# A change to a kernel

A Trainium2 kernel in raw Bass. Each change is traced through the code before it is run; then its result is given, and at the end why.

## The inputs

From the reference program:

~~~python
D_MODEL = 1024
BATCH = 1
SEQ = 512
DEPTH = 2
DEC_BATCH = 8
DEC_SEQ = 4
PAST_LEN = 512
PAGE_SIZE = 128
N_MIXERS = 2
N_ATTN_LAYERS = (DEPTH + 1) // 2
N_REC_LAYERS = DEPTH // 2
N_HEADS = 16
HEAD_DIM = D_MODEL // N_HEADS
KV_GROUPS = 2
HEADS_PER_GROUP = N_HEADS // KV_GROUPS
CMP_BLOCK = 32
CMP_STRIDE = 16
CMP_HIDDEN = 256
SEL_BLOCK = 64
SEL_TOPK = 16
WINDOW = 512
Q_BLOCK = 64
NSA_Q_COLS = N_HEADS * HEAD_DIM
NSA_KV_COLS = 6 * KV_GROUPS * HEAD_DIM
NSA_IN_COLS = NSA_Q_COLS + NSA_KV_COLS + 3 * N_HEADS
ATTN_SCALE = HEAD_DIM ** -0.5
FORCE_SCORE = 1e6
NEG_INF = -1e30
D_RNN = D_MODEL
RG_BLOCKS = 4
RG_BLOCK_DIM = D_RNN // RG_BLOCKS
RG_CONV = 4
RG_C = 8.0
D_FF = 3 * D_MODEL
FFN_CONV = 3
D_PLE = 256
ALPHA = (2 * DEPTH) ** 0.25
BETA = (8 * DEPTH) ** -0.25
LN_EPS = 1e-5
kernel_name = 'nsa_rglru_convffn_hybrid_step'
~~~

The reference program's inputs, by name, type and shape:

~~~text
x_prompt: float32 [1, 512, 1024]
x_sample: float32 [8, 4, 1024]
cache_nsa_kv: float32 [1, 40, 128, 4, 2, 64]
cache_nsa_win: float32 [1, 8, 512, 2, 2, 64]
state_rglru_h: float32 [1, 8, 1024]
state_rglru_conv: float32 [1, 8, 3, 1024]
state_ffn_conv: float32 [2, 8, 2, 6144]
page_table: int32 [8, 4]
p_prompt: float32 [2, 1, 512, 256]
p_sample: float32 [2, 8, 4, 256]
nsa_w_in: float32 [1, 1024, 1840]
nsa_w_out: float32 [1, 1024, 1024]
nsa_cmp_pe: float32 [1, 2, 32, 64]
nsa_cmp_w1: float32 [1, 2, 32, 64, 256]
nsa_cmp_b1: float32 [1, 2, 256]
nsa_cmp_w2: float32 [1, 2, 256, 64]
rg_w_in: float32 [1, 1024, 2048]
rg_conv_w: float32 [1, 4, 1024]
rg_conv_b: float32 [1, 1024]
rg_gate_a_w: float32 [1, 4, 256, 256]
rg_gate_a_b: float32 [1, 1024]
rg_gate_x_w: float32 [1, 4, 256, 256]
rg_gate_x_b: float32 [1, 1024]
rg_lambda: float32 [1, 1024]
rg_w_out: float32 [1, 1024, 1024]
ffn_w_up: float32 [2, 1024, 6144]
ffn_conv_w: float32 [2, 3, 6144]
ffn_conv_b: float32 [2, 6144]
ffn_w_down: float32 [2, 3072, 1024]
ln_mix_g: float32 [2, 1024]
ln_mix_b: float32 [2, 1024]
ln_ffn_g: float32 [2, 1024]
ln_ffn_b: float32 [2, 1024]
ple_w_proj: float32 [2, 256, 1024]
ple_w_gate: float32 [2, 1024, 1024]
~~~

## The kernel

This version passes the check below. Parts that the changes do not touch are left out, as marked.

~~~python
from contextlib import ExitStack
import numpy as np
import concourse.bass as bass
from concourse import mybir
F32 = mybir.dt.float32
F32R = mybir.dt.float32r
BF16 = mybir.dt.bfloat16
I32 = mybir.dt.int32
ALU = mybir.AluOpType
ACT = mybir.ActivationFunctionType
AX_X = mybir.AxisListType.X
P = 128
D = 1024
KT = D // P
SEQ = 512
NB, NS = 8, 4
HALF = 272
# ... lines 18 to 31 left out
CH = KT * P
# ... lines 33 to 67 left out
RAWS, SLOTS, AHEAD = 2, 4, 3
# ... lines 69 to 83 left out
def build(nc, a, outs):
    ctx = ExitStack()
    with ctx:
# ... lines 87 to 91 left out
        RING_AT = nc.sbuf_base
        RAW_AT = RING_AT - 4 * RAWS * CH
# ... lines 94 to 96 left out
        X_AT = nc.sbuf_base
        GL_AT = X_AT - 4 * OPW
# ... lines 99 to 101 left out
        IDENT, ONES = sb("IDENT", P), sb("ONES", P)
# ... lines 103 to 105 left out
        SMALL = sb("SMALL", 512)
# ... lines 107 to 111 left out
        def over(name, base, col, cols):
            return nc.alloc_sbuf_tensor_at(name, [P, cols], F32R, offset=base + 4 * col)[:, :]
        PS = ctx.enter_context(nc.psum_tensor("PS", [P, 8, 512], F32))
        def carve(at, sizes):
            views = []
            for n in sizes:
                views.append(ARENA[:, at:at + n])
                at += n
            assert at <= NA, (at, NA)
            return views, at
        sizes = [8192, 1024, 192, 256, 256, 192, 16, 128, 2048, 1024, 1024, 1024]
        (CACHE, VM, KS, QS, KC, GT, GS, _, KT4, KR, XPR, VH_), at = carve(0, sizes)
        (W2, AT, HS, HPR, GTC), _ = carve(at, [256, 578, 1024, 128, TOK])
        at_kcz, at_kt4 = sum(sizes[:7]), sum(sizes[:8])
        KKH = over("KKH", RAW_AT, 0, 2048).rearrange("p (g k) -> p g k", g=2)
        KKL = over("KKL", ARENA_AT, at_kt4 + 2048, 2048).rearrange("p (g k) -> p g k", g=2)
        VH, VL = over("VH", ARENA_AT, at_kt4 + 4096, 1024), over("VL", ARENA_AT, at_kt4 + 1024, 1024)
        SC, ZERO = KT4[:, 0:512], SMALL[:, 499:500]
        VCZ = over("VCZ", ARENA_AT, at_kt4 + 512, 512)
        KCD = over("KCD", ARENA_AT, at_kcz, 128).rearrange("p (x g c) -> p x g c", x=2, g=2)
        (PB,), _ = carve(at, [2048])
        QF = X[:, 0:NJ * SEQ].rearrange("p (j t) -> p j t", j=NJ)
        QS2 = [t[:, 0:NJ * SEQ].rearrange("p (j t) -> p j t", j=NJ) for t in (GH, GL)]
        PCH = [GH[:, 4096:4608], over("PCH1", ARENA_AT, at + 2048, 512)]
        PCL = [[GL[:, 4096:4352], GL[:, 4352:4608]], [over("PCL1", X_AT, 4096, 256), XH[:, 4352:4608]]]
        def shares(name, base, col, kts):
            return over(name, base, col, 2 * kts * 512).rearrange("p (r k q) -> p r k q", r=2, k=kts)
        PTSH = [shares("PTSH0", RING_AT, 4096, 2), shares("PTSH1", RING_AT, 0, 4)]
        PTSL = [shares("PTSL0", RING_AT, 6144, 2), shares("PTSL1", X_AT, 0, 4)]
# ... lines 141 to 146 stand in the diff
        OS2 = [VH_[:, 0:P], VH_[:, P:2 * P]]
        OTMP = VH_[:, 512:704]
        PTM2 = [KT4[:, 1024 + 384 * e:1408 + 384 * e].rearrange("p (r q) -> p r q", r=3) for e in range(2)]
        PMS2 = [KT4[:, 512 * e:512 * e + 512] for e in range(2)]
        (PP, SQ, RS, LT, PRAW), at_ln = carve(0, [KT * TOK, 2 * TOK, TOK, 2 * TOK, 2 * TOK])
        (EXT, CV, G1, PR, ST, CS), _ = carve(at_ln, [4 * U, 4 * U, U, TOK, 48 * 16, 48 * 18])
        (MP, XS2, DELTA), _ = carve(16160, [TOK, TOK, TOK])
        SQ8 = [PP[:, k * TOK:(k + 1) * TOK] for k in range(KT)]
        EV = (SQ[:, 0:TOK], SQ[:, TOK:2 * TOK])
        XSUM_ = LT[:, TOK:2 * TOK]
        (REC, RR, VV, REXT, RCV, RTM, LAST), _ = carve(0, [KT * TOK, KT * TOK, KT * TOK, 2 * UR, UR, 2 * TOK, 8 * 36])
        def t3(ap, n=KT):
            return ap.rearrange("p (k t) -> p k t", k=n)
        X3, PP3, REC3, RR3, VV3 = t3(X[:, :]), t3(PP), t3(REC), t3(RR), t3(VV)
        XH3, XL3 = t3(XH[:, 0:KT * TOK]), t3(XL[:, 0:KT * TOK])
        GH3, GL3 = t3(GH[:, 0:KT * TOK]), t3(GL[:, 0:KT * TOK])
        OPERANDS = ((XH, XL, XH3, XL3), (GH, GL, GH3, GL3))
        def with_params(buf):
            return buf[:, 0:KT * 2 * DW].rearrange("p (k h t) -> p k h t", k=KT, h=2)
        def par(name, k=0, n=1):
            return PAR[:, PCOL[name] + k:PCOL[name] + k + n]
        def half(ap, h):
            return ap[:, h * HALF:(h + 1) * HALF]
        def halves(ap):
            return ap.rearrange("p (h t) -> p h t", h=2)
        def cached(op, b, gg):
            at = op[:, :].rearrange("p (m c) -> p m c", m=8)[:, :, gg * 256 + 32 * b:gg * 256 + 32 * b + 32]
            return at.rearrange("p m (n c) -> p n m c", n=PAGES)
# ... lines 175 to 198 left out
        hid_sum, hid_ready, w2_done, w2_took = sem("hid_sum"), sem("hid_ready"), sem("w2_done"), sem("w2_took")
# ... lines 200 to 202 left out
        s_done, negmax_ready, p_ready = sem("s_done"), sem("negmax_ready"), sem("p_ready")
        c_ready = sem("c_ready")
        pt_done, pt_act, pt_dve, pv_done = sem("pt_done"), sem("pt_act"), sem("pt_dve"), sem("pv_done")
        o_ready, ot_done, ot_hi, ot_lo = sem("o_ready"), sem("ot_done"), sem("ot_hi"), sem("ot_lo")
        mean_done, sq_ready, var_done = sem("mean_done"), sem("sq_ready"), sem("var_done")
        shift_done, shift_took, d_ready = sem("shift_done"), sem("shift_took"), sem("d_ready")
        delta_ready, x_biased = sem("delta_ready"), sem("x_biased")
        dg_hi, dg_lo, gb_ready, ev_ready = sem("dg_hi"), sem("dg_lo"), sem("gb_ready"), sem("ev_ready")
        r0_ready, n_ready = sem("r0_ready"), sem("n_ready")
        v_ready, xs_ready, pair_ready = sem("v_ready"), sem("xs_ready"), sem("pair_ready")
        ext_free, old_in, tap0_done, gelu_done = (sem("ext_free"), sem("old_in"),
                                                                      sem("tap0_done"), sem("gelu_done"))
        prod_done = sem("prod_done")
        ph_ready, pl_ready = sem("ph_ready"), sem("pl_ready")
        y_ready = sem("y_ready")
        rec_ready, m_ready, lam_ready, sp_ready = sem("rec_ready"), sem("m_ready"), sem("lam_ready"), sem("sp_ready")
        sig_ready, a_ready, sqrt_ready, h_ready = (sem("sig_ready"), sem("a_ready"), sem("sqrt_ready"),
                                                          sem("h_ready"))
        IN_COUNT = {name: 8 * n for n, name in enumerate(("x", "ln1_0", "x1", "ln1_1"))}
        MID_COUNT = {"ffn0": 1, "ln2_0": 25, "rec": 33, "gated": 41, "ffn1": 49, "ln2_1": 73}
        XS_PER_LN, FUSED = 8, 3
        PROD0 = (2, 2 + 24 + 8 + 2)
        GATED0 = 26
        EXT0 = (4, 4 + 48 + 4)
        def group(n):
            m = (n % 8) // 2
            return (3 - n // 8 if n % 2 else n // 8), 4 * (m // 2), m % 2
# ... lines 230 to 235 stand in the diff
        CMP_SCORES_AT = {4 * 6 + 1: 2, 4 * 7 + 1: 3}
        CMP_TRANS_AT = {1: 0, 4 * 1 + 1: 1, 4 * 7 + 1: 2, 4 * 8 + 1: 3}
        CMP_MASK_AT = {2: 1, 4 * 6 + 1: 2, 4 * 7 + 1: 3}
        CMP_SCALE_AT = {3: 1, 4 * 6 + 2: 2, 4 * 7 + 2: 3}
        FIRST_BLOCK, CMP_BLOCK_AT = [], {}
        n_blocks = 0
        for u in range(64):
            FIRST_BLOCK.append(n_blocks)
            n_blocks += 1 if narrow(u) else 2
            if u in CMP_TRANS_AT:
                CMP_BLOCK_AT[CMP_TRANS_AT[u]] = n_blocks
                n_blocks += 1
        FIRST_BLOCK += [n_blocks + v for v in range(5)]
        def blocks_done(u):
            return FIRST_BLOCK[u] + (1 if narrow(u) else 2)
        def scores_of(u, r=None):
            w = P * (unit(u)[0] + 1)
            if narrow(u):
                both = PS[:, 2 * (u % 2), 0:2 * w].rearrange("p (r k) -> p r k", r=2)
            else:
                both = PS[:, 2 * (u % 2):2 * (u % 2) + 2, 0:w]
            return both if r is None else both[:, r, :]
        def sums_of(n):
# ... lines 259 to 264 left out
        def side_by_side(dst, u, r):
            at = dst[:, :, 0:unit(u)[0] + 1, (u % 4) * P:(u % 4 + 1) * P]
            return at if r is None else at[:, r]
        def block_of(u, r, m):
            w = P * (unit(u)[0] + 1)
            if r is None:
# ... lines 271 to 284 left out
        def maxima(v):
            at = 208 + 24 * (v % 2)
            return SMALL[:, at:at + 3], SMALL[:, at + 4:at + 6], SMALL[:, at + 8:at + 13], SMALL[:, at + 16:at + 19]
# ... lines 288 to 295 left out
        def wait_taken(eng, o, t=None):
            who, n = taken(o)
            if t is None:
# ... lines 299 to 305 left out
        def dyn(n, t, k):
            return n if t is None else k * t + n
# ... lines 308 to 368 left out
        def _(pool):
# ... lines 370 to 378 left out
            chain.did(g.memset(IDENT[:, :], 0.0))
# ... lines 380 to 385 left out
            chain.did(g.affine_select(out=IDENT[:, :], in_=IDENT[:, :], compare_op=ALU.not_equal, fill=1.0, base=0,
# ... lines 387 to 390 left out
            chain.did(g.affine_select(out=before, in_=before, compare_op=ALU.is_ge, fill=NEG, base=0,
                                      pattern=[[-1, P]], channel_multiplier=1))
            cm = CMASK[:, :].rearrange("p (i c) -> p i c", i=4)
            chain.did(g.affine_select(out=cm, in_=cm, compare_op=ALU.is_ge, fill=NEG, base=-31,
                                      pattern=[[P, 4], [-16, 32]], channel_multiplier=1))
            chain.did(g.affine_select(out=SMALL[:, 0:1], in_=SMALL[:, 0:1], compare_op=ALU.is_ge, fill=0.0, base=-31,
                                      pattern=[[0, 1]], channel_multiplier=1))
            chain.sync()
            chain.did(g.tensor_copy(DIAG[:, :], IDENT[:, :]))
# ... lines 400 to 405 left out
            for kv in range(2):
                pool.wait_ge(act_took, kv + 1)
                for gg in range(2):
                    for pr in range(2):
                        src = KR[gg * 64:gg * 64 + 64, kv * 512 + pr * 256:kv * 512 + pr * 256 + 256]
                        dst = XPR[pr * 64:pr * 64 + 64, kv * 512 + gg * 256:kv * 512 + gg * 256 + 256]
# ... lines 412 to 416 left out
            pool.wait_ge(act_took, 7)
            gsc = a["gate_scratch"]
            with nc.allow_non_contiguous_dma(reason="48 gates per sampled token, 4 bytes each"):
                for h in range(2):
                    for bs in range(4 * NS):
                        rows = gsc[h].rearrange("(b j s) r -> b s j r", b=4, j=NJ)[bs // NS, bs % NS]
                        pool.dma_start(rows, GTC[0:48, h * HALF + HP + bs:h * HALF + HP + bs + 1]).then_inc(gate_dma, 16)
            pool.wait_ge(gate_dma, 16 * 32)
            for h in range(2):
                pool.dma_start(GS[:, h * 6:h * 6 + 6], gsc[h]).then_inc(gate_dma, 16)
            def load_cache(hb):
                for bb in range(4):
                    b = 4 * hb + bb
                    for n in range(PAGES):
                        pg = pool.value_load(PAGE[0:1, b * PAGES + n:b * PAGES + n + 1], min_val=0,
                                             max_val=a["cache_sel"].shape[0] // P - 1)
                        pool.dma_start(kept(hb, 0)[:, bb, n, :], a["cache_sel"][bass.ds(pg * P, P), :])\
                            .then_inc(cache_landed[hb], 16)
            pool.wait_ge(cs_lo, 4)
            load_cache(0)
            for bb in range(4):
                pool.dma_start(CACHE[:, 4096 + bb * 1024:4096 + (bb + 1) * 1024], a["cache_win"][bb])\
                    .then_inc(cache_landed[0], 16)
# ... lines 440 to 453 stand in the diff
            load_cache(1)
            pool.wait_ge(pv_done, 16)
            pool.dma_start(X[:, :], a["x"]).then_inc(x_back, 16)
            g.memset(SMALL[:, 502:503], 0.0).then_inc(phase_end, 1)
            def tail(layer, ph):
                base_a = taken(O0[f"ffn{layer}"])[1] - 1
                at_phase(pool, ph)
                pool.dma_start(ST[:, :], a["ffn_state"][layer]).then_inc(st_landed, 16)
                pool.dma_start(PRAW[:, :], a["p"][layer]).then_inc(p_landed, 16)
                pool.wait_ge(st_landed, 16 * (layer + 1))
                nb = 48 * layer
                for t in range(3):
                    for n in range(16):
                        f = (n // 2) if n % 2 == 0 else 24 + n // 2
                        e = EXT[:, (n % 4) * U:(n % 4 + 1) * U]
                        es = e[:, 2 + SEQ:U].rearrange("p (b c) -> p b c", b=NB)
                        cv = CV[:, (n % 4) * U:(n % 4) * U + UO]
                        pool.wait_ge(ext_free, 16 * t + (nb + 4 * layer + n + 1))
                        g.tensor_copy(CWS[:, 4 * (n % 4):4 * (n % 4) + 4],
                                      par(f"conv{layer}", 32 * t + 4 * f, 4)).then_inc(pool_chain, 1)
                        g.tensor_copy(es[:, :, 0:2], ST[:, 128 * t + 16 * f:128 * t + 16 * f + 16]
                                      .rearrange("p (b c) -> p b c", b=NB)).then_inc(old_in, 1)
                        pool.wait_ge(act_took, 16 * t + (base_a + n + 1))
# ... lines 477 to 501 left out
        def _(act):
# ... lines 503 to 530 left out
            for n in range(15):
# ... lines 532 to 538 left out
                elif n < 6:
                    at = {2: 0, 3: 2, 4: 1, 5: 3}[n] * SEQ
                    chain.did(s.activation(KT4[:, at:at + SEQ].rearrange("p (h t) -> p h t", h=2),
# ... lines 542 to 566 left out
            def q_hi(at):
                for j in range(at, at + 4, 2):
# ... lines 569 to 571 left out
            for n in range(8):
# ... lines 573 to 581 left out
                else:
# ... lines 583 to 586 left out
                    chain.did(s.activation(hs, hs, ACT.Gelu_apprx_tanh, bias=bt))
                    s.activation(hp, hp, ACT.Gelu_apprx_tanh, bias=bt).then_inc(hid_ready, 1)
# ... lines 589 to 606 left out
                            s.activation(KKH[64 * x:64 * x + 64, gg, :], KT4[64 * gg:64 * gg + 64, 0:1024],
                                         ACT.Copy).then_inc(qk_hi, 1)
                    act.wait_ge(tr_done, 2)
                    for r in (32, 64):
                        ins = s.activation(VM[r:r + 4, :].rearrange("p (h c) -> p h c", h=2), PS[r:r + 4, 4:6, :], ACT.Copy)
                        if r == 32:
                            chain.did(ins)
                    ins.then_inc(tr_took, 1)
            def compressed_values():
                act.wait_ge(w2_done, 2)
                act.wait_ge(vcz_clear, 1)
                for r in range(4):
                    ins = s.activation(VCZ[32 * r:32 * r + 32, 64 * r:64 * r + 64],
                                       PS[32 * r:32 * r + 32, 5, 64 * (r % 2):64 * (r % 2) + 64], ACT.Copy)
                    if r < 3:
                        chain.did(ins)
                ins.then_inc(w2_took, 1)
            def compressed_sampled():
                vm = VM[0:32, :].rearrange("p (h c) -> p h c", h=2)
                chain.did(s.activation(vm[:, 0, :], PS[0:32, 1, :], ACT.Copy))
                s.activation(vm[:, 1, :], PS[0:32, 3, :], ACT.Copy).then_inc(w2_took, 1)
                act.wait_ge(w2_took, 3)
                s.activation(SMALL[:, 509:510], SMALL[:, 1:2], ACT.Copy).then_inc(phase_end, 1)
            P4 = PB.rearrange("p (u r k) -> p u r k", u=2, r=2)
# ... lines 631 to 644 stand in the diff
            def cmp_exp(c):
                act.wait_ge(sc_masked, c + 1)
                s.activation(SC, SC, ACT.Exp).then_inc(pc_ready, 1)
            def cmp_hi_part(c):
                m = CMP_BLOCK_AT[c]
                act.wait_ge(pt_done, m + 1)
                s.activation(PCH[c % 2], PS[:, 4 + m % 2, :], ACT.Copy).then_inc(pt_act, 1)
            def out_hi(n):
                act.wait_ge(pv_done, n + 1)
                s.activation(heads_of(XH3, n), sums_of(n), ACT.Copy).then_inc(ot_hi, 1)
            cmp_exp(0)
            compressed_values()
# ... lines 657 to 662 stand in the diff
                    out_hi(n - 2)
                for m, r in blocks_of(u):
                    act.wait_ge(pt_done, m + 1)
# ... lines 666 to 673 stand in the diff
            out_hi(15)
            def sample_exps(v):
                u = 64 + v
                nm, _, sm, _ = maxima(v)
                act.wait_ge(negmax_ready, u + 1)
                act.wait_ge(pt_done, blocks_done(62 + v) if v < 2 else transposed(u - 1))
                for r in range(2):
                    chain.did(s.activation(P4[:, u % 2, r, :], PS[:, 2 * (u % 2) + r, :], ACT.Exp,
                                           bias=nm[:, 1 + r:2 + r], accum_out=sm[:, 1 + r:2 + r]))
                    reg = fresh(PMS2[v % 2], r + 1)
                    chain.did(s.activation(reg, reg, ACT.Exp, bias=nm[:, 1 + r:2 + r], accum_out=sm[:, 3 + r:4 + r]))
                reg = fresh(PMS2[v % 2], 0, 32)
                s.activation(reg, reg, ACT.Exp, bias=nm[:, 0:1], accum_out=sm[:, 0:1]).then_inc(p_ready, 1)
            def sample_copy(v):
                act.wait_ge(pt_done, transposed(65 + v))
                if v >= 2:
                    act.wait_ge(pv_done, 16 + v - 1)
                s.activation(PT2[v % 2][:, 1, :], PS[:, 5, :], ACT.Copy).then_inc(pt_act, 1)
            def sample_out_hi(hb):
                act.wait_ge(ot_done, hb + 1)
                xo = XH3[:, :, hb * HALF + HP:(hb + 1) * HALF].rearrange("p j (b s) -> p b j s", b=4)
                s.activation(xo, sample_out(hb).rearrange("p (b j s) -> p b j s", b=4, j=NJ), ACT.Copy).then_inc(ot_hi, 1)
            sample_exps(0)
            sample_exps(1)
# ... lines 698 to 712 left out
            def centred(idx, o0, layer=None):
                def part(k):
# ... lines 715 to 718 left out
                    if layer is not None:
# ... lines 720 to 740 left out
            def normal_hi(idx, k, outh, sem_h, bias):
                act.wait_ge(n_ready, 8 * idx + k + 1)
                s.activation(outh[:, k, :], X3[:, k, :], ACT.Identity, bias=bias).then_inc(sem_h, 1)
            def tail(layer):
# ... lines 745 to 748 left out
                base = O0[f"ffn{layer}"]
                nb = 48 * layer
                def tap_source(m):
                    n, o = m % 16, base + 24 * (m // 16) + m % 16
# ... lines 753 to 756 left out
                    if m < EARLY:
                        act.wait_ge(ev_ready, EARLY * layer + m + 1)
                        src, bias = halves(EV[m % 2]), SMALL[:, 401 + 2 * m:402 + 2 * m]
                    else:
                        src, bias = banks(o), ZERO
                    s.activation(e[:, 2:2 + SEQ].rearrange("p (h t) -> p h t", h=2), src[:, :, 0:HP], ACT.Identity, bias=bias)\
                        .then_inc(act_chain, 1)
                    s.activation(es[:, :, :, 2:6], src[:, :, HP:HALF].rearrange("p h (b s) -> p h b s", b=4),
                                 ACT.Identity, bias=bias).then_inc(act_took, 1)
# ... lines 766 to 774 left out
                splits.after(base)
# ... lines 776 to 778 left out
                splits.after(base + 1)
# ... lines 780 to 783 left out
                splits.after(base + 2)
                tap_source(3)
                splits.after(base + 3)
                for t in range(3):
                    for n in range(16):
# ... lines 789 to 791 left out
                        splits.after(base + 24 * t + n)
# ... lines 793 to 796 left out
                        if t == 0 and n >= 8:
                            k = n - 8
                            act.wait_ge(in_lo, IN_COUNT[f"ln1_{layer}"] + k + 1)
                            s.activation(X3[:, k, :], X3[:, k, :], ACT.Identity, bias=par(f"ln_mb{layer}", k)).then_inc(x_biased, 1)
                    if t < 2:
                        for n in range(8):
                            act.wait_ge(tile_done, base + 24 * t + 16 + n + 1)
                            splits.after(base + 24 * t + 16 + n)
# ... lines 805 to 808 left out
                centred(idx, base + 64)
# ... lines 810 to 843 left out
            s.activation(SMALL[:, 40:48], SMALL[:, 40:48], ACT.Exp, scale=-1.0).then_inc(sp_ready, 1)
# ... lines 845 to 860 left out
            for n in range(8):
                o = O0["rgate"] + 2 * n
                act.wait_ge(tile_done, o + 1)
                s.activation(halves(RR3[:, n, :]), banks(o), ACT.Sigmoid, bias=par("ga_b", n)).then_inc(act_took, 1)
# ... lines 865 to 867 left out
                s.activation(halves(RTM[:, (n % 2) * TOK:(n % 2 + 1) * TOK]), banks(o + 1), ACT.Sigmoid,
                             bias=par("gx_b", n)).then_inc(act_took, 1)
# ... lines 870 to 873 left out
            for n in range(8):
                s.activation(RR3[:, n, :], RR3[:, n, :], ACT.Exp, scale=SMALL[:, 48 + n:49 + n]).then_inc(a_ready, 1)
# ... lines 876 to 893 left out
        def _(dve):
# ... lines 895 to 943 left out
            def q_lo(at):
                for j in range(at, at + 4, 2):
# ... lines 946 to 950 left out
            def cmp_mask(c):
                i = CMP_BLOCKS[c]
                dve.wait_ge(sc_done, c + 1)
                if c:
                    dve.wait_ge(pt_done, CMP_BLOCK_AT[c - 1] + 1)
# ... lines 956 to 963 left out
            for n in range(8):
# ... lines 965 to 967 left out
                if n % 2:
                    dve.wait_ge(tile_done, o + 1)
                    dve.wait_ge(act_took, taken(o - 1)[1])
                    if n == 5:
                        dve.wait_ge(w2_done, 1)
# ... lines 973 to 1005 left out
                if n == 5:
                    dve.wait_ge(qk_hi, 4)
                    for gg in range(2):
                        rows = slice(64 * gg, 64 * gg + 64)
                        for x in range(2):
                            sub_lo(KKL[64 * x:64 * x + 64, gg, :], KT4[rows, 0:1024], KKH[rows, gg, :], qk_lo)
                    dve.wait_ge(qk_lo, 17)
                    v.tensor_copy(VCZ, ZERO.to_broadcast([P, 512])).then_inc(vcz_clear, 1)
            def compressed_values():
                dve.wait_ge(w2_took, 2)
                for r in range(4):
                    v.tensor_tensor(VCZ[32 * r:32 * r + 32, 256 + 64 * r:320 + 64 * r],
                                    PS[32 * r:32 * r + 32, 5, 64 * (r % 2):64 * (r % 2) + 64],
                                    VCZ[32 * r:32 * r + 32, 64 * r:64 * r + 64].bitcast(F32), ALU.subtract).then_inc(qk_lo, 1)
            g0 = GT[:, 0:48].rearrange("p (h r) -> p h r", r=3)[:, :, 0:1]
            dve.wait_ge(dve_took, 4)
            chain.did(v.tensor_scalar(g0, g0, SMALL[:, 0:1], None, ALU.mult))
            v.memset(SMALL[:, 6:7], 0.0).then_inc(phase_end, 1)
            SCL = SMALL[:, 168:174]
            P4 = PB.rearrange("p (u r k) -> p u r k", u=2, r=2)
            def neg_max(u):
                dve.wait_ge(s_done, u + 1)
                nm = SMALL[:, 16 + 2 * (u % 2):18 + 2 * (u % 2)]
                v.tensor_reduce(nm, scores_of(u), AX_X, ALU.max, negate=True)\
# ... lines 1030 to 1037 stand in the diff
                sm = SMALL[:, 192:208]
                chain.did(v.tensor_reduce(sm, sc3, AX_X, ALU.add))
                chain.sync()
                chain.did(v.reciprocal(sm, sm))
                chain.sync()
                chain.did(v.tensor_tensor(sm, sm, GT[:, 48 * i:48 * i + 48].rearrange("p (h r) -> p h r", r=3)[:, :, 0],
                                          ALU.mult))
                chain.sync()
                v.tensor_tensor(sc3, sc3, sm.unsqueeze(2).to_broadcast([P, 16, 32]), ALU.mult).then_inc(pc_scaled, 1)
            def cmp_lo_part(c):
                m = CMP_BLOCK_AT[c]
                dve.wait_ge(pt_act, m + 1)
                for jq in range(2):
                    cols = slice(256 * jq, 256 * jq + 256)
                    ins = v.tensor_tensor(PCL[c % 2][jq], PS[:, 4 + m % 2, cols], PCH[c % 2][:, cols].bitcast(F32),
                                          ALU.subtract)
                    if jq == 0:
                        chain.did(ins)
                ins.then_inc(pt_dve, 1)
            def out_lo(n):
                dve.wait_ge(ot_hi, n + 1)
                sub_lo(heads_of(XL3, n), sums_of(n), heads_of(XH3, n), ot_lo)
            neg_max(0)
            neg_max(1)
            chain.sync()
            cmp_scale(0)
# ... lines 1064 to 1082 stand in the diff
                    cmp_scale(CMP_SCALE_AT[u])
            out_lo(14)
            out_lo(15)
            for e in range(2):
                chain.did(v.memset(PMS2[e], 0.0))
            chain.sync()
            def sample_max(x):
                u = 64 + x
                nm, nm2, _, _ = maxima(x)
                pms, mb = PMS2[x % 2], small_scores(x)
                dve.wait_ge(s_done, u + 1)
                if x >= 2:
                    dve.wait_ge(pt_done, transposed(u - 1))
                w0 = PS[:, 2 * (u % 2) + 1, 0:4]
                chain.did(v.tensor_tensor(w0, w0, SMASK[:, 4:8], ALU.add))
                chain.did(v.tensor_copy(pms[:, 0:32], mb[:, 0:32]))
                for r in (1, 2):
                    chain.did(v.tensor_tensor(fresh(pms, r), mb[:, 32 * r:32 * r + 4], SMASK[:, 0:4], ALU.add))
                chain.sync()
                chain.did(v.memset(pms[:, NC:NC + 1], NEG))
                chain.did(v.tensor_reduce(nm[:, 1:3], PS[:, 2 * (u % 2):2 * (u % 2) + 2, :], AX_X, ALU.max, negate=True))
                chain.did(v.tensor_reduce(nm2, pms[:, 160:480].rearrange("p (r c) -> p r c", r=2)[:, :, 0:4], AX_X, ALU.max,
                                          negate=True))
                chain.sync()
                chain.did(v.tensor_reduce(nm[:, 0:1], pms[:, 0:32], AX_X, ALU.max, negate=True))
                v.tensor_tensor(nm[:, 1:3], nm[:, 1:3], nm2, ALU.min).then_inc(negmax_ready, 1)
            def sample_copy(x):
                dve.wait_ge(pt_done, transposed(65 + x))
# ... lines 1111 to 1114 left out
            def sample_scales(x):
# ... lines 1116 to 1119 left out
                chain.did(v.reciprocal(sc, sums[:, 0:3]))
# ... lines 1121 to 1171 left out
            def param_columns(layer):
                bh, bl = OPERANDS[1 - layer][0:2]
                for i, name in enumerate(("ln_mg", "ln_mb")):
                    col = lambda t: with_params(t)[:, :, :, HALF + i:HALF + i + 1].rearrange("p k h t -> p k (h t)")
                    src = par(f"{name}{layer}", 0, KT).unsqueeze(2).to_broadcast([P, KT, 2])
                    chain.did(v.tensor_copy(col(bh), src))
                    chain.sync()
                    v.tensor_tensor(col(bl), src, col(bh).bitcast(F32), ALU.subtract).then_inc(gb_ready, 1)
            def centred(idx, o0, scale, layer=None):
# ... lines 1181 to 1199 left out
                def lo(k):
                    if layer is not None:
# ... lines 1202 to 1255 left out
            def lo_part(k, outh, outl, sem_h, h0, sem_l, idx, bias):
                dve.wait_ge(sem_h, h0 + k + 1)
                dve.wait_ge(n_ready, 8 * idx + k + 1)
                v.scalar_tensor_tensor(out=outl[:, k, :], in0=X3[:, k, :], scalar=bias, in1=outh[:, k, :].bitcast(F32),
# ... lines 1260 to 1262 left out
            def tail(layer):
# ... lines 1264 to 1266 left out
                base = O0[f"ffn{layer}"]
# ... lines 1268 to 1274 left out
                def early(n):
                    o = base + n
# ... lines 1277 to 1297 left out
                splits.after(base)
# ... lines 1299 to 1308 left out
                splits.after(base + 1)
# ... lines 1310 to 1312 left out
                splits.after(base + 2)
                splits.after(base + 3)
# ... lines 1315 to 1337 left out
                for t in range(3):
                    for n in range(16):
                        taps(16 * t + n)
                        if t or n >= EARLY:
                            splits.after(base + 24 * t + n)
                        if n % 2 == 1:
                            product(8 * t + n // 2)
                    if t < 2:
                        for n in range(8):
                            dve.wait_ge(x_biased, KT * layer + n + 1)
                            residual(base + 24 * t + 16 + n, n, 1.0 if t else ALPHA)
                            splits.after(base + 24 * t + 16 + n)
# ... lines 1350 to 1352 left out
                centred(idx, base + 64, 1.0)
# ... lines 1354 to 1419 left out
            chain.did(v.reciprocal(q, q))
# ... lines 1421 to 1526 left out
        def _(pe):
            mm, tr = nc.tensor.matmul, nc.tensor.transpose
            def wt(ring, c, k):
                at = (c % SLOTS) * CH + k * P
                return ring[:, at:at + P]
            def chunk_ready(c, t=None):
                pe.wait_ge(lo_ready, dyn(c + 1, t, 24))
            def tile(o, c, ks, xh, xl, x0, rows=P, t=None, each=None, width=HALF):
# ... lines 1535 to 1538 left out
                for n, k in enumerate(ks):
                    if each:
                        each(n)
                    for w, parts in ((wt(HI, c, k), (xh, xl)), (wt(LO, c, k), (xh,))):
                        for x in parts:
                            for h in range(2):
                                first = n == 0 and w is not None and x is xh and parts[-1] is xl
# ... lines 1546 to 1559 left out
            for n in range(8):
# ... lines 1561 to 1567 left out
                for m in range(8):
                    for w, parts in ((wt(HI, c, m), (h_, l_)), (wt(LO, c, m), (h_,))):
                        for x in parts:
                            first, last = m == 0 and x is h_ and len(parts) == 2, m == 7 and len(parts) == 1
# ... lines 1572 to 1575 left out
                if n == 3:
# ... lines 1577 to 1586 left out
                    ins.then_inc(w2_done, 1)
                    pe.wait_ge(consts_ready, 1)
                    for i in range(4):
                        c0 = (i // 2) * HALF + P * (i % 2)
                        tr(PS[:, 5, 64 + 48 * i:112 + 48 * i], GTC[0:48, c0:c0 + P], IDENT[0:48, 0:48])
                    for r in range(2):
                        for kt in range(4):
                            ins = tr(PS[:, 6 + r, kt * P:(kt + 1) * P],
                                     KT4[:, (2 + r) * SEQ + kt * P:(2 + r) * SEQ + (kt + 1) * P], IDENT[:, :])
                    ins.then_inc(tr_done, 1)
                if n == 4:
                    pe.wait_ge(w2_took, 1)
                    pe.wait_ge(qk_lo, 8)
                    for row, tl in ((32, 3), (64, 5)):
                        for b in range(NB):
                            ins = mm(PS[row:row + 4, 4 + b // 4, (b % 4) * P:(b % 4 + 1) * P],
                                     KS[:, tl * 32 + 4 * b:tl * 32 + 4 * b + 4], IDENT[:, :], start=True, stop=True)
# ... lines 1604 to 1610 left out
            def compressed():
# ... lines 1612 to 1619 left out
                for r in range(4):
                    for gg in range(2):
                        for hh in range(2):
                            ins = mm(PS[32 * r:32 * r + 32, 5, gg * HD:gg * HD + HD],
                                     HPR[:, hh * 64 + gg * 32:hh * 64 + gg * 32 + 32],
                                     W2[:, 128 + hh * 64:128 + hh * 64 + 64], start=hh == 0, stop=hh == 1)
                ins.then_inc(w2_done, 1)
            P4 = PB.rearrange("p (u r k) -> p u r k", u=2, r=2)
            def scores(u):
                i, j, gg = unit(u)
                w = P * (i + 1)
                q = QS2[gg][:, j, i * P:(i + 1) * P]
                at = scores_of(u)
                if u >= 2:
                    pe.wait_ge(p_ready, u - 1)
                for r in (slice(0, 2),) if narrow(u) else (0, 1):
                    k4 = lambda t: t[:, gg, :].rearrange("p (r k) -> p r k", r=2)[:, r, 0:w]
                    mask = DMASK[:, :].unsqueeze(1).to_broadcast([P, 2, P]) if narrow(u) else DMASK[:, :]
                    mm(at[:, r, :], q, k4(KKH), start=True, stop=False)
                    mm(at[:, r, :], q, k4(KKL), start=False, stop=False)
                    ins = mm(at[:, r, w - P:w], DIAG[:, :], mask, start=False, stop=True)
                ins.then_inc(s_done, 1)
            def trans(u, r, m):
                for x, rr in enumerate((0, 1) if r is None else (r,)):
# ... lines 1644 to 1650 stand in the diff
                pe.wait_ge(pc_scaled, c + 1)
                pe.wait_ge(pt_dve, m - 1)
                for n in range(4):
                    ins = tr(PS[:, 4 + m % 2, n * P:(n + 1) * P], SC[:, n * P:(n + 1) * P], IDENT[:, :])
                ins.then_inc(pt_done, 1)
            def cmp_values(n):
                c = 2 * (n // 8) + n % 2
                if n == 0:
                    pe.wait_ge(qk_lo, 21)
                pe.wait_ge(pt_dve, CMP_BLOCK_AT[c] + 1)
                if n >= 2:
                    pe.wait_ge(ot_lo, n - 1)
                if n in (6, 7):
                    pe.wait_ge(sc_masked, n - 3)
                jq = group(n)[1] // 4
                at = PS[:, 6 + n % 2, :].rearrange("p (b e t) -> p b e t", b=2, e=2)
                hi, lo = PCH[c % 2][:, 256 * jq:256 * jq + 256], PCL[c % 2][jq]
                for e in range(2):
                    for m, (v0, pc) in enumerate(((0, hi), (256, hi), (0, lo))):
                        mm(at[:, :, e, :], VCZ[:, v0 + P * e:v0 + P * e + P],
                           pc.rearrange("p (b t) -> p b t", b=2), start=m == 0 and e == 0, stop=False)
            def values(n, quarter):
                at = PS[:, 6 + n % 2, :]
                blocks = [(r, kt) for r in range(2) for kt in range(group(n)[0] + 1)]
                lo, hi = len(blocks) * quarter // 4, len(blocks) * (quarter + 1) // 4
                if quarter == 0:
                    pe.wait_ge(pt_dve, blocks_done(4 * n + 3))
                for x in range(lo, hi):
                    r, kt = blocks[x]
                    vs = slice(r * SEQ + kt * P, r * SEQ + kt * P + P)
                    for m, (vv, pt) in enumerate(((VH, PTSH[n % 2]), (VL, PTSH[n % 2]), (VH, PTSL[n % 2]))):
                        ins = mm(at, vv[:, vs], pt[:, r, kt, :], start=False, stop=x == len(blocks) - 1 and m == 2)
# ... lines 1683 to 1696 left out
            def other_scores(x):
# ... lines 1698 to 1703 left out
                for r in range(2):
                    for bb in range(4):
                        at = (2 + 2 * r) * 32 + 4 * (4 * hb + bb)
                        ins = mm(small_scores(x)[32 * bb:32 * bb + 32, 32 * (r + 1):32 * (r + 1) + 4], query(hb, gg, bb),
                                 KS[rows, at:at + 4], start=True, stop=True)
                ins.then_inc(s_done, 1)
            def sample_trans(x):
# ... lines 1711 to 1714 left out
                for r in range(2):
                    for kt in range(4):
                        tr(PS[:, 4 + r, kt * P:(kt + 1) * P], P4[:, u % 2, r, kt * P:(kt + 1) * P], IDENT[:, :])
                for r in range(3):
                    ins = tr(probs_t()[:, r, :], PMS2[x % 2][:, P * r:P * r + 96], IDENT[:, :])
                ins.then_inc(pt_done, 1)
            def sample_values(x):
                hb, gg = x // 2, x % 2
                pe.wait_ge(pt_act, transposed(65 + x))
                pe.wait_ge(pt_dve, transposed(65 + x))
                pe.wait_ge(negmax_ready, 66 if x == 0 else 68)
                pe.wait_ge(o_ready, x)
                ptm = PTM2[x % 2]
                seqs = [(slice(32 * bb, 32 * bb + 32), slice((4 * hb + bb) * P + gg * HD, (4 * hb + bb) * P + gg * HD + HD))
                        for bb in range(4)]
                for r in range(3):
                    for out, cols in seqs:
                        ins = mm(cached_sums(x)[out, r, :], ptm[0:96, r, out], VM[0:96, cols], start=True, stop=r == 0)
                    if r:
                        for n in range(PAGES):
                            for bb, (out, cols) in enumerate(seqs):
                                ins = mm(cached_sums(x)[out, r, :], PT2[x % 2][:, r - 1, n * P + 32 * bb:n * P + 32 * bb + 32],
                                         kept(hb, r - 1)[:, bb, n, P + gg * HD:P + gg * HD + HD], start=False, stop=n == PAGES - 1)
                ins.then_inc(pv_done, 1)
            def sample_turn(hb):
                pe.wait_ge(o_ready, 2 * hb + 2)
                tr(sample_out(hb), OS2[hb], IDENT[:, :]).then_inc(ot_done, 1)
            compressed()
            pe.wait_ge(qk_hi, 4)
            pe.wait_ge(qk_lo, 17)
# ... lines 1745 to 1756 stand in the diff
                        pe.wait_ge(pt_dve, m - 1)
                    trans(u, r, m).then_inc(pt_done, 1)
                if u in CMP_TRANS_AT:
                    cmp_trans(CMP_TRANS_AT[u])
                if n:
                    values(n - 1, u % 4)
                if u in CMP_SCORES_AT:
                    pe.wait_ge(ot_lo, n - 1)
                    cmp_scores(CMP_SCORES_AT[u])
                if u % 4 == 3:
                    cmp_values(n)
            cached_scores(0)
            for quarter in range(4):
                values(15, quarter)
            pe.wait_ge(ot_lo, 15)
            other_scores(0)
            pe.wait_ge(ot_lo, 16)
            other_scores(1)
            sample_trans(0)
            sample_values(0)
            sample_trans(1)
            cached_scores(1)
            pe.wait_ge(pt_dve, transposed(66))
# ... lines 1780 to 1819 left out
            def tail(layer):
                ah, al, ah3, al3 = OPERANDS[layer]
                bh, bl, bh3, bl3 = OPERANDS[1 - layer]
                base, c0 = O0[f"ffn{layer}"], C0[f"ffn{layer}"]
                in0, mid0 = IN_COUNT[f"ln1_{layer}"], MID_COUNT[f"ffn{layer}"]
                pe.wait_ge(gb_ready, 2 * layer + 2)
                for t in range(3):
                    for n in range(16):
                        m = 24 * t + n
                        if m < EARLY:
                            tile(base + m, c0 + m, range(KT), with_params(bh), with_params(bl), 0, width=DW,
                                 each=(lambda k: beside_first(layer, k)) if n == 0 else None)
                        else:
                            tile(base + m, c0 + m, range(KT), ah3, al3, 0,
                                 each=(lambda k: pe.wait_ge(in_lo, in0 + k + 1)) if m == EARLY else None)
                    for n in range(8):
                        m = 24 * t + 16 + n
                        tile(base + m, c0 + m, range(KT), bh3, bl3, 0,
# ... lines 1838 to 1879 left out
def lay_out(x):
# ... lines 1881 to 1907 left out
    col = lambda v: v.reshape(-1, P).T
    cols = []
    for i in (0, 1):
        taps = np.concatenate([z["ffn_conv_w"][i], z["ffn_conv_b"][i][None]], axis=0)
        cols += [channels(taps.T), col(z["ln_mix_g"][i]), col(z["ln_mix_b"][i]),
                 col(z["ln_ffn_g"][i]), col(z["ln_ffn_b"][i])]
    pe = z["nsa_cmp_pe"][0].reshape(2, 2, 8, 2, HD).transpose(3, 4, 0, 2, 1).reshape(P, 32)
    cols += [col(z["rg_conv_w"][0].reshape(-1)), col(z["rg_conv_b"][0]), col(z["rg_gate_a_b"][0]), col(z["rg_gate_x_b"][0]),
             col(z["rg_lambda"][0]), col(z["nsa_cmp_b1"][0].reshape(-1)), pe,
# ... lines 1917 to 1975 left out
~~~

## The check

Each version is built for the chip and then run in the instruction-level simulator with its race detector on. The run must end, and the outputs must be finite and agree with the reference within bounds. A version can fail by a data race, a semaphore race, a deadlock, NaN or inf, wrong values, a read of memory that it has not written, or a refusal by the build. The simulator fills memory that was never written with NaN and refuses most reads of bytes that still belong to an earlier tile.

## Change 1, to the kernel above

~~~diff
--- before.py
+++ after.py
@@ -141,6 +141,12 @@
         CACHE1 = [nc.alloc_sbuf_tensor_at(name, [P, 4096], F32, offset=base)[:, :]
                   for name, base in (("SEL1", GH_AT), ("WIN1", GL_AT))]
         KEPT = [[CACHE[:, 0:4096], CACHE[:, 4096:8192]], CACHE1]
+        def shares_at(name, base, col, step):
+            return [nc.alloc_sbuf_tensor_at(f"{name}{r}", [P, 512], F32, offset=base + 4 * (col + step * r))[:, :] for r in range(2)]
+        PB4 = PB.rearrange("p (u r k) -> p u r k", u=2, r=2)
+        P_OF = [[PB4[:, e, r, :] for r in range(2)] for e in range(2)]
+        P_OF += [shares_at("PQ0", RING_AT, 4608, 1024), shares_at("PQ1", RING_AT, 6656, 1024)]
+        P_OF += [shares_at("PQ2", RING_AT, 1536, 2048), shares_at("PQ3", X_AT, 1536, 2048)]
         def kept(hb, r):
             return KEPT[hb][r].rearrange("p (b n c) -> p b n c", b=4, n=PAGES)
         PT2 = [t.rearrange("p (r k) -> p r k", r=2) for t in (XPR, KR)]
@@ -230,6 +236,12 @@
         def unit(u):
             i, j0, gg = group(u // 4)
             return i, j0 + u % 4, gg
+        def home(u):
+            if u < 32:
+                return u % 4
+            return u % 2 if u < 38 or u % 4 < 2 else 2 + u % 4
+        def before_in_home(u):
+            return max([x for x in range(u) if home(x) == home(u)], default=None)
         def narrow(u):
             return unit(u)[0] < 2
         CMP_BLOCKS = (0, 3, 1, 2)
@@ -440,14 +452,13 @@
             pool.wait_ge(kv_out, 32)
             g.memset(SMALL[:, 501:502], 0.0).then_inc(phase_end, 1)
             pool.dma_start(outs["win_old"], a["win_copy"]).then_inc(out_dma, 16)
-            P4 = PB.rearrange("p (u r k) -> p u r k", u=2, r=2)
             for u in range(64):
                 i, j, gg = unit(u)
                 w = P * (i + 1)
                 pool.wait_ge(c_ready, u + 1)
                 for r in range(2):
-                    pr = P4[:, u % 2, r, 0:w]
-                    c = 160 + 2 * (u % 2) + r
+                    pr = P_OF[home(u)][r][:, 0:w]
+                    c = 160 + 2 * (u % 4) + r
                     g0 = 48 * i + 3 * (2 * j + gg) + 1 + r
                     g.tensor_scalar(pr, pr, SMALL[:, c:c + 1], GT[:, g0:g0 + 1], ALU.mult, ALU.mult).then_inc(ps_ready, 1)
             pool.wait_ge(s_done, 64)
@@ -631,14 +642,15 @@
             def exps(u):
                 w = P * (unit(u)[0] + 1)
                 act.wait_ge(negmax_ready, u + 1)
-                if u >= 2:
-                    act.wait_ge(pt_done, blocks_done(u - 2))
+                if before_in_home(u) is None:
+                    act.wait_ge(w2_done, 2)
                 else:
-                    act.wait_ge(w2_done, 2)
+                    act.wait_ge(pt_done, blocks_done(before_in_home(u)))
                 for r in range(2):
                     c = 2 * (u % 2) + r
-                    ins = s.activation(P4[:, u % 2, r, 0:w], scores_of(u, r), ACT.Exp,
-                                       bias=SMALL[:, 16 + c:17 + c], accum_out=SMALL[:, 64 + c:65 + c])
+                    at = 64 + 2 * (u % 4) + r
+                    ins = s.activation(P_OF[home(u)][r][:, 0:w], scores_of(u, r), ACT.Exp,
+                                       bias=SMALL[:, 16 + c:17 + c], accum_out=SMALL[:, at:at + 1])
                     if r == 0:
                         chain.did(ins)
                 ins.then_inc(p_ready, 1)
@@ -657,6 +669,7 @@
             exps(0)
             exps(1)
             compressed_sampled()
+            exps(2)
             for u in range(64):
                 n = u // 4
                 if u % 4 == 0 and n >= 2:
@@ -666,8 +679,8 @@
                     s.activation(side_by_side(PTSH[n % 2], u, r), block_of(u, r, m), ACT.Copy).then_inc(pt_act, 1)
                 if u in CMP_TRANS_AT:
                     cmp_hi_part(CMP_TRANS_AT[u])
-                if u < 62:
-                    exps(u + 2)
+                if u < 61:
+                    exps(u + 3)
                 if u in CMP_MASK_AT:
                     cmp_exp(CMP_MASK_AT[u])
             out_hi(14)
@@ -1030,8 +1043,8 @@
                     .then_inc(negmax_ready, 1)
             def one_over_sum(u):
                 dve.wait_ge(p_ready, u + 1)
-                v.reciprocal(SMALL[:, 160 + 2 * (u % 2):162 + 2 * (u % 2)],
-                             SMALL[:, 64 + 2 * (u % 2):66 + 2 * (u % 2)]).then_inc(c_ready, 1)
+                at = 2 * (u % 4)
+                v.reciprocal(SMALL[:, 160 + at:162 + at], SMALL[:, 64 + at:66 + at]).then_inc(c_ready, 1)
             def cmp_scale(c):
                 i = CMP_BLOCKS[c]
                 dve.wait_ge(pc_ready, c + 1)
@@ -1064,19 +1077,21 @@
             one_over_sum(0)
             compressed_values()
             one_over_sum(1)
+            neg_max(2)
+            one_over_sum(2)
             for u in range(64):
                 n = u // 4
                 if u % 4 == 0 and n >= 2:
                     out_lo(n - 2)
-                if u < 62:
-                    neg_max(u + 2)
+                if u < 61:
+                    neg_max(u + 3)
                 for m, r in blocks_of(u):
                     dve.wait_ge(pt_act, m + 1)
                     sub_lo(side_by_side(PTSL[n % 2], u, r), block_of(u, r, m), side_by_side(PTSH[n % 2], u, r), pt_dve)
                 if u in CMP_TRANS_AT:
                     cmp_lo_part(CMP_TRANS_AT[u])
-                if u < 62:
-                    one_over_sum(u + 2)
+                if u < 61:
+                    one_over_sum(u + 3)
                 if u in CMP_MASK_AT:
                     cmp_mask(CMP_MASK_AT[u])
                 if u in CMP_SCALE_AT:
@@ -1644,7 +1659,7 @@
                     kts = unit(u)[0] + 1
                     for kt in range(kts):
                         at = (x * kts + kt) * P
-                        ins = tr(PS[:, 4 + m % 2, at:at + P], P4[:, u % 2, rr, kt * P:(kt + 1) * P], IDENT[:, :])
+                        ins = tr(PS[:, 4 + m % 2, at:at + P], P_OF[home(u)][rr][:, kt * P:(kt + 1) * P], IDENT[:, :])
                 return ins
             def cmp_trans(c):
                 m = CMP_BLOCK_AT[c]
@@ -1745,12 +1760,13 @@
             wait_taken(pe, O0["cmp"] + 7)
             scores(0)
             scores(1)
+            scores(2)
             for u in range(64):
                 n = u // 4
-                if u == 2:
+                if u == 1:
                     pe.wait_ge(w2_took, 3)
-                if u < 62:
-                    scores(u + 2)
+                if u < 61:
+                    scores(u + 3)
                 for m, r in blocks_of(u):
                     pe.wait_ge(ps_ready, 2 * u + 2 if r is None else 2 * u + r + 1)
                     if m >= 2:
~~~

### Trace

1. Hunks in order.
 - Addresses: new names PQ0..PQ3, two [P,512] F32 pieces each. PQ0 is at ring columns 4608 and 5632, PQ1 at 6656 and 7680, PQ2 at 1536 and 3584, PQ3 at X columns 1536 and 3584. P_OF has six homes.
 - `home(u)` and `before_in_home(u)` choose the home of each unit and its previous user.
 - Pool: scales P_OF[home(u)]; reciprocal columns become 160..167.
 - ACT `exps`: waits on `before_in_home`; sums go to SMALL 64..71.
 - ACT loop: `exps(2)` in the prologue, then `exps(u+3)`.
 - DVE: `one_over_sum` columns rotate over four; `neg_max` and `one_over_sum` lead by three.
 - PE: `trans` reads P_OF; `scores` leads by three; the `w2_took` wait moves from u == 2 to u == 1.

2. Score banks. `scores(u)` writes banks 2*(u%2) onward after `pe.wait_ge(p_ready, u - 1)`, so scores(3) waits for exps(1) and scores(38) for p_ready 37, which is exps(36). Each bank pair is read before it is rewritten. The same wait guards the negated maxima in SMALL 16..19: neg_max(38) needs s_done 39, so exps(36) has read them. This closes on the p_ready wait.

3. Prologue. Does scores(2) or scores(4) overwrite the sampled products in banks 1 and 3 that `compressed_sampled` reads? Units 0..3 have i=0 and are narrow, so scores(2) touches bank 0 and scores(3) bank 2. scores(4) is wide, takes banks 0 and 1, and is now issued at u=1 after `pe.wait_ge(w2_took, 3)`. The moved wait is in the right place. ACT issues compressed_sampled before exps(2), and exps(0) and exps(1) do not need scores(4), so no cycle arises there.

4. What the spare homes overlap. PTSH0 starts at ring column 4096 with [r,k,q] sizes 2,2,512: r0k1 is 4608..5119 and r1k1 is 5632..6143, which is PQ0. PTSL0 starts at 6144: its k1 pieces are 6656 and 7680, which is PQ1. PTSH1 starts at 0 with k=4: r0k3 is 1536..2047 and r1k3 is 3584..4095, which is PQ2. PTSL1's k3 pieces are PQ3. A home is thus safe only while the k piece is idle.

5. Homes 2 and 3, u < 32. Even groups n=0,2,4,6 have i = n//8 = 0, so they use k0 only and leave k1 idle. Their first use, exps(2) and exps(3), has no earlier user and waits `w2_done` 2, which follows the earlier PE work in the ring. The last users are u=30 and 31. Group 8 has i=1 and writes k1 from u=32. That ACT copy waits for trans(32), which follows trans(30) and trans(31) in PE order; the Trainium skill's TensorE page says matmuls complete in program order. DVE's PTSL0 write waits `pt_act` after that. Closed.

6. Reuse across the switch. home(32)=0 has previous user 28, 33 has 29, 34 has 32, 35 has 33, 36 has 34, 37 has 35. Can this deadlock? exps(37) is issued by ACT at u=34 and waits for trans(35). PE at u=35 first runs scores(38), which needs exps(36) only. exps(36), issued at ACT u=33, needs trans(34); PE at u=34 first needs exps(35), which needs trans(33). PE at u=33 first needs exps(34), which needs trans(32). trans(32) needs the low part of the first block of unit 31, and ACT copied both blocks of 31 before it reached exps(34). DVE reaches that low part after neg_max(34), whose scores need exps(32). For trans(35), the `pt_dve, m - 1` wait reaches the compressed block after u=33, already handled by ACT ahead of exps(36). No cycle.

7. Sum and reciprocal columns. exps(38) overwrites the sum of unit 34; its negmax wait follows DVE's one_over_sum(34). one_over_sum(38) overwrites the columns Pool used for unit 34; ACT passed trans(34) at u=34, and trans(34) waits for ps_ready. Later, 42's previous user is 38, and 40's is 36. Closed for the printed accesses; other users of SMALL 66..71 in left-out lines cannot be examined.

8. Homes 4 and 5. home(38): 38 is not below 38 and 38%4 = 2, so home is 4, which is PQ2. Is PTSH1 k3 idle when exps(38) writes it? Group 7 (u=28..31) is odd with i = 3 - 7//8 = 3, so its values use kt 0..3. `values(n - 1, u % 4)` runs values(7, 0..3) at u=32..35. There are 8 blocks, so quarter 1 reads (0,2),(0,3), and quarter 3 reads (1,2),(1,3). The last reads `pt[:, 1, 3, :]` of PTSH1, ring columns 3584..4095, at PE's u=35.

9. When exps(38) runs. ACT issues `exps(u + 3)` at u=35. Unit 38 is in group 9 with i=2, w=384, so its r=1 activation writes columns 3584..3967. Its waits:
 - `negmax_ready` 39, from neg_max(38) and so scores(38). PE issues scores(38) at the top of u=35, before trans(35) and before values(7,3).
 - `before_in_home(38)` is None because no earlier unit has home 4. The branch waits only `w2_done` 2, satisfied long before.
 - ACT's own previous wait is pt_done for the one narrow block of unit 35. PE issues values(7,3) after that trans.
 - `out_hi(7)`, which waits pv_done 8, comes at ACT u=36, after exps(38). The latest values wait already passed is out_hi(6), pv_done 7.

10. Could anything else on the path cover it? DVE's neg_max(38) stands before its u=35 low part and waits only s_done. No compressed step is at u=35 (CMP_TRANS_AT has 1, 5, 29, 33). scores(38) finishing says nothing about later matmuls. ACT and PE are separate queues, so PE's reads of PTSH1 r1k3 for group 7 and ACT's write of PQ2 r1 have no order between them. The r0 piece is safe: values(7,1) at u=33 precedes trans(35), which ACT has waited for.

11. exps(39), home 5, is issued at ACT u=36 after out_hi(7), so PQ3 is ordered after values(7). Later odd groups have i=2 and leave k3 idle. At the end, the load of X waits `pv_done` 16, after trans(63). sample_exps(0) and (1) use homes 0 and 1, last used by units 60 and 61, and wait for units 62 and 63. These close.

12. Weighing. Deadlock and unwritten reads were not found. The fault is at the first use of home 4: exps(38) r=1 writes ring columns 3584..3967 while values(7,3) may still read them as PTSH1 r1k3. The missing order holds on every schedule, and a race detector should report it before any output comparison. The remaining doubt is whether the detector sees an unordered pair whose accesses happen not to overlap in time. The forecast is a data race.

Verdict before the run: it fails with a data race (chance of passing: 12 in 100).

### Result

The version failed with a data race.

~~~text
RaceCondition: Single-core race (core 0)
WRITE(PQ21_68) without proper synchronization with prior op READ(PTSH1_58) which is PE instruction #1849, but this WRITE is only synchronized with PE instructions through #1844.
Prior Instruction I-10233 :  PE Matmult out=[dt.float32@PS_set+3584:[[4096, 128], [1, 512]]] in=[dt.float32r@PTSH1_58_set+3584:[[4096, 128], [1, 512]], dt.float32r@VL_52_set+896:[[1024, 128], [1, 128]]] start_tensor_calc=False stop_tensor_calc=False tile_size=(128, 128) tile_position=(0, 0) 
Current Instruction I-2871 : ACT Activation out=[dt.float32@PQ21_68_set:[[512, 128], [1, 384]], dt.float32@SMALL_set+69:[[512, 128], [1, 1]]] in=[dt.float32@PS_set+512:[[4096, 128], [1, 384]], dt.float32@SMALL_set+17:[[512, 128], [1, 1]], 1, 0] func=ActivationFunctionType.Exp  update:S[p_ready]++1
~~~

## Trying a fix

Steps 8 to 10 found this fault. WRITE(PQ21_68) is r=1 of exps(38), 384 columns wide; READ(PTSH1_58) at +3584 is r1k3 in values(7,3). ACT is synchronized with PE only through #1844, and the read is #1849. The first use of home 4 lacks a wait for pv_done 8.

~~~diff
--- before.py
+++ after.py
@@ -645,4 +645,6 @@
                 if before_in_home(u) is None:
                     act.wait_ge(w2_done, 2)
+                    if home(u) >= 4:
+                        act.wait_ge(pv_done, 8)
                 else:
                     act.wait_ge(pt_done, blocks_done(before_in_home(u)))
~~~

The eighth pv_done follows values(7,3), so the first writes to homes 4 and 5 come after group 7's reads; later odd groups leave k3 idle. No cycle arises: at u=35 PE needs only exps(36) for scores(38), and trans(35) precedes the values. ACT waits for the same count one unit later in out_hi(7). The remaining risk is a later race in left-out ring or SMALL accesses that this fault hid. Chance of passing: 86 in 100.

The patched version passed the check.

The run confirms that the `pv_done` 8 wait cures the fault and that no other fault shows in the check; the version was not run on a chip. That values(7,3) raises the eighth `pv_done` rests on left-out lines and on `out_hi`. All homes stay; what is given up is overlap of `exps(38)` with that quarter. Home 5 gains nothing, since `exps(39)` already follows `out_hi(7)`. By the printed order, issuing the first `exps` of home 4 after `out_hi(7)` would give the same order.

## Why change 1 failed

Rule (code and message): the first write to a reused piece must be ordered after the last read by its previous tenant, here by a wait in ACT before it. Before the change the shares stood in `PB`, apart from `PTSH1`, and each reuse of a slot was guarded by `blocks_done(u - 2)`, so no `exps` had to wait for a `values` quarter.

A chip is exposed too: the Trainium skill's architecture page states that engines run in parallel and that unsynced access to the same memory is a real hazard. Whether the write wins on a given run was not run.

The trace in hindsight. The forecast was right. Steps 8 to 10 decided it: they named the very pair in the message. Step 10 is wrong on one point that changes nothing: it says that no compressed step is at u=35, but PE issues `cmp_values(8)` there. That call stands after `values(7,3)`, and ACT waits for nothing from it before `exps(38)`, so it gives no order for the pair. Step 12's doubt, whether the detector reports an unordered pair, is settled by the message. Step 7 left other users of the sum columns open because of left-out lines; the patched version keeps those columns and passes, so the check finds no fault there. The first-use wait on `w2_done` for homes 2 and 3 in step 5 rested partly on left-out lines as well, and it also stands in the patched version. The trace named no second fault.

To carry over. When a change puts a new buffer over an idle slice of a tile, check the first use separately: it must be ordered after the last use of that slice by the previous tenant, for example by its own wait or by one that its engine has already passed, and not only after earlier uses under the new name. Here that meant comparing the trip of the first `exps` in a home with the trip of the `out_hi` that waits for the last `values` quarter.
